# A change to a kernel

A Trainium2 kernel in raw Bass. Each change is traced through the code before it is run; then its result is given, and at the end why.

## The inputs

From the reference program:

~~~python
D_MODEL = 1024
BATCH = 1
SEQ = 256
DEPTH = 2
CHUNK = 64
HEAD_DIM = 64
SB_HEADS = 4
SB_WIDTH = SB_HEADS * HEAD_DIM
SB_BLOCK = 128
POOL_WINDOWS = (2, 4, 8, 16)
N_POOL_GROUPS = len(POOL_WINDOWS)
POOL_GROUP = 64
POOL_WIDTH = N_POOL_GROUPS * POOL_GROUP
SW_Q_HEADS = 8
SW_KV_HEADS = 2
SW_GROUP = SW_Q_HEADS // SW_KV_HEADS
SW_WINDOW = 128
SW_WINDOW_CHUNKS = SW_WINDOW // CHUNK
SW_Q_WIDTH = SW_Q_HEADS * HEAD_DIM
SW_KV_WIDTH = SW_KV_HEADS * HEAD_DIM
ROPE_THETA = 10000.0
IN_SPLITS = (SB_WIDTH, SB_WIDTH, SB_WIDTH, POOL_WIDTH, SW_Q_WIDTH, SW_KV_WIDTH, SW_KV_WIDTH)
IN_COLS = sum(IN_SPLITS)
SPLIT_POINTS = tuple(int(v) for v in np.cumsum(IN_SPLITS)[:-1])
N_BRANCH = 3
D_FF = 2816
N_EXPERTS = 8
TOP_K = 2
D_FF_EXPERT = 3584
MOE_BLOCK = 256
N_DENSE = (DEPTH + 1) // 2
N_MOE = DEPTH // 2
LN_EPS = 1e-5
DEEPNORM_ALPHA = (2 * DEPTH) ** 0.25
DEEPNORM_BETA = (8 * DEPTH) ** -0.25
kernel_name = 'hybrid_streaming_sb_pool_swa_moe_trunk'
~~~

The reference program's inputs, by name, type and shape:

~~~text
x: float32 [1, 256, 1024]
c: float32 [1, 1024]
w_mod_mix: float32 [2, 1024, 3072]
b_mod_mix: float32 [2, 3072]
w_in: float32 [2, 1024, 1792]
w_pool: float32 [2, 4, 64, 64]
pool_scale: float32 [2, 256]
sinks: float32 [2, 8]
w_gate: float32 [2, 1024, 3072]
w_branch_a: float32 [2, 256, 1024]
w_branch_b: float32 [2, 256, 1024]
w_branch_c: float32 [2, 512, 1024]
w_out: float32 [2, 1024, 1024]
ln_mix_g: float32 [2, 1024]
ln_mix_b: float32 [2, 1024]
w_mod_ffn: float32 [2, 1024, 3072]
b_mod_ffn: float32 [2, 3072]
ffn_w1: float32 [1, 1024, 2816]
ffn_w3: float32 [1, 1024, 2816]
ffn_w2: float32 [1, 2816, 1024]
w_router: float32 [1, 1024, 8]
b_router: float32 [1, 8]
exp_w1: float32 [1, 8, 1024, 3584]
exp_w3: float32 [1, 8, 1024, 3584]
exp_w2: float32 [1, 8, 3584, 1024]
ln_ffn_g: float32 [2, 1024]
ln_ffn_b: float32 [2, 1024]
~~~

## The kernel

This version passes the check below. Parts that the changes do not touch are left out, as marked.

~~~python
from contextlib import ExitStack
import numpy as np
import concourse.bass as bass
from concourse import mybir
F32 = mybir.dt.float32
F32R = mybir.dt.float32r
I32 = mybir.dt.int32
ALU = mybir.AluOpType
ACT = mybir.ActivationFunctionType
AX_X = mybir.AxisListType.X
P = 128
D = 1024
KD = D // P
SEQ = 256
TT = SEQ // P
# ... lines 16 to 22 left out
D_FF, D_FFE, EXPERTS = 2816, 3584, 8
# ... lines 24 to 27 left out
BANK = 512
# ... lines 29 to 33 left out
C_BAND = 4 * P
# ... lines 35 to 109 left out
MIX = Stretch(mix_stream(), raw=SPLIT)
# ... lines 111 to 113 left out
EXPERT = Stretch(_expert)
assert EXPERT.n % RING == 0
NP = len(EXPERT_PANELS)
# ... lines 117 to 120 left out
PANEL_PIECES = 6
assert PANEL_PIECES % RING == 0 and PANEL_PIECES % SPLIT == 0
LAYER_PIECES = MIX.n_used + DENSE.n_used
# ... lines 124 to 141 left out
def trunk(nc, I, consts, out):
    with ExitStack() as ctx:
        def sb(name, shape, dt=F32, scope=ctx):
            return scope.enter_context(nc.sbuf_tensor(name, shape, dt))
# ... lines 146 to 151 left out
        hbuf = sb("hbuf", [P, TT, D])
# ... lines 153 to 189 left out
        h_lo = sb("h_lo", [P, TT, D], F32R, scope=ffn)
        h_hi = sb("h_hi", [P, TT, D], F32R, scope=ffn)
        yacc = sb("yacc", [P, TT, D], scope=ffn)
# ... lines 193 to 199 left out
        place = sb("place", [P, 2, SEQ], scope=ffn)
# ... lines 201 to 206 left out
        ps = ctx.enter_context(nc.psum_tensor("ps", [P, 8, BANK], F32))
# ... lines 208 to 257 left out
        pick_ready, place_sent, place_ready = sem("pick_ready"), sem("place_sent"), sem("place_ready")
        gathered_hi = [sem(f"gathered_hi{b}") for b in range(2)]
        gathered_lo = [sem(f"gathered_lo{b}") for b in range(2)]
        xg_hi_ready = [sem(f"xg_hi_ready{b}") for b in range(2)]
        xg_lo_ready = [sem(f"xg_lo_ready{b}") for b in range(2)]
        y_act, y_dve, scattered, added = sem("y_act"), sem("y_dve"), sem("scattered"), sem("added")
# ... lines 264 to 266 left out
        def bank(b, n=BANK):
            return ps[:, b, 0:n]
        @block.sync
        def _(sp):
            sp.sem_inc(piece_used, RING)
            sp.sem_inc(split_used, SPLIT)
# ... lines 273 to 336 left out
        def _(gp):
# ... lines 338 to 353 left out
            for layer in range(DEPTH):
# ... lines 355 to 363 left out
                gp.sem_inc(acc_free, 1)
# ... lines 365 to 373 left out
                else:
                    gp.wait_ge(x_ready, 4)
                    nc.gpsimd.memset(yacc[:, :, :], 0.0).then_inc(yacc_zero, 1)
                    nc.gpsimd.memset(zeros[:, :].bitcast(F32), 0.0).then_inc(zeros_set, 1)
                    for b in range(2):
                        gp.wait_ge(gathered_lo[b], EXPERTS)
                    ln_rows(I["ln_ffn_g"][1], I["ln_ffn_b"][1])
        @block.scalar
        def _(act):
# ... lines 383 to 405 left out
            def keep_turned(sub, t, held):
                for c in range(2):
                    act.wait_ge(hT_sent, sub * 4 + 2 * t + c + 1)
                    A(actT_raw[:, 4 * c:4 * c + 4, t * P:(t + 1) * P],
                      bank(held + 2 * t + c).rearrange("p (k q) -> p k q", k=4), ACT.Copy).then_inc(hT_raw_ready, 1)
            def turned_h(sub, t, held):
                keep_turned(sub, t, held)
                act.wait_ge(hT_raw_ready, sub * 4 + 2 * t + 2)
                for c in range(2):
                    at = (slice(None), slice(4 * c, 4 * c + 4), slice(t * P, (t + 1) * P))
                    A(actT_hi[at], actT_raw[at], ACT.Copy).then_inc(hT_hi_ready, 1)
# ... lines 417 to 424 left out
            def route_norms(sub, n, held, ahead):
                def high_h(t):
                    A(h_hi[:, t, :], hbuf[:, t, :], ACT.Copy).then_inc(hh_ready, 1)
# ... lines 428 to 446 left out
            for layer in range(DEPTH):
# ... lines 448 to 455 left out
                def probs_T(t):
                    act.wait_ge(pT_sent, layer * 2 + t + 1)
                    A(probT[:, :, :], ps[:, 4:6, :].rearrange("p b (i q) -> p (b i) q", q=P), ACT.Copy).then_inc(pT_ready, 1)
                def yc_out(t):
                    act.wait_ge(yc_sent, layer * 2 + t + 1)
                    A(yT[:, 4:8, t * P:(t + 1) * P], bank(6).rearrange("p (i q) -> p i q", q=P), ACT.Copy).then_inc(yc_ready, 1)
                def after(j):
                    if j in (1, 3, 5):
                        used(j)
                        n = j // 2
                        for t in range(TT):
                            A(proj[:, t, n * BANK:(n + 1) * BANK], bank(2 * t + n % 2), ACT.Copy).then_inc(proj_ready, 1)
# ... lines 468 to 472 left out
                    if j == 5:
                        act.wait_ge(z_sent, layer + 1)
                        A(z[:, 0:1024], ps[:, 4:6, :].rearrange("p b q -> p (b q)"), ACT.Copy)
                        A(z[:, 1024:1536].rearrange("p (b q) -> p b q", b=2), ps[:, 6:8, 0:256], ACT.Copy).then_inc(z_ready, 1)
                        act.wait_ge(z_ready, layer + 1)
                        chain.step(A(soft, z[:, :], ACT.Abs))
                    if j == 6:
                        used(j)
                        for t in range(TT):
# ... lines 482 to 484 left out
                            A(proj[:, t, VC:PROJ], bank(2 * t + 1)[:, P:2 * P], ACT.Copy).then_inc(proj_ready, 1)
# ... lines 486 to 491 left out
                    if j == 11:
# ... lines 493 to 497 left out
                        A(yT[:, 0:2, :], bank(7).rearrange("p (k q) -> p k q", k=2), ACT.Copy).then_inc(ya_ready, 1)
                    if j == 12:
                        act.wait_ge(pool_sent, layer + 1)
                        A(proj[:, :, QA:KA], bank(7).rearrange("p (k q) -> p k q", k=2), ACT.Copy).then_inc(pooled_ready, 1)
                        A(v_even[0:HD, :], proj[0:HD, 1, VC:PROJ], ACT.Copy)
                        A(v_even[HD:P, :], proj[HD:P, 0, VC:PROJ], ACT.Copy).then_inc(v_ready, 1)
# ... lines 504 to 519 left out
                    if j >= 8 and j % 2 == 0 and j <= 18:
                        used(j)
                        g = (j - 8) // 2
                        for t in range(TT):
                            A(gates[:, t, g * BANK:(g + 1) * BANK], bank(2 * t + g % 2), ACT.Sigmoid).then_inc(gate_ready, 1)
                    if j == 17:
# ... lines 526 to 528 left out
                        A(actT_hi[:, 0:4, :], yT[:, 0:4, :], ACT.Copy).then_inc(yT_hi_ready, 1)
                    if j == 19:
                        act.wait_ge(yc_ready, layer * 2 + 2)
                        A(actT_hi[:, 4:8, :], yT[:, 4:8, :], ACT.Copy).then_inc(yT_hi_ready, 1)
# ... lines 533 to 536 left out
                def merged_T(n):
                    act.wait_ge(mT_sent, layer * 2 + n + 1)
                    A(actT_hi[:, 4 * n:4 * n + 4, :].rearrange("p k (t q) -> p t k q", t=TT),
                      ps[:, 2 - 2 * n:4 - 2 * n, :].rearrange("p t (k q) -> p t k q", k=4), ACT.Copy).then_inc(mT_hi_ready, 1)
# ... lines 541 to 549 left out
                def panel_events(stretch, panels, split_base, panel0, blocks):
                    first_b = {stretch.split_no[i]: p[1] for i, p in enumerate(stretch.pieces) if p[0] == "B" and p[2] == 0}
                    last = {(p[0], p[1]): stretch.split_no[i] for i, p in enumerate(stretch.pieces) if p[0] != "mod"}
                    last = {v: k for k, v in last.items()}
                    last_turn = stretch.split_no[stretch.pieces.index(("C", len(panels) - 2, last_turn_after(panels)))]
                    def gT_part(p):
                        act.wait_ge(gT_sent, panel0 + p + 1)
                        w = panels[p]
                        for b in range(blocks):
                            ins = A(gT_parts(p, panels)[0][:, b, 0:w // P, :], ps[:, HW1 + 2 * b, 0:w].rearrange("p (c q) -> p c q", q=P), ACT.Copy)
                        ins.then_inc(gT_hi_ready, 1)
                    def after(j):
                        kind, p = last.get(j, ("", 0))
                        if kind == "A":
# ... lines 564 to 567 left out
                            for b in range(blocks):
# ... lines 569 to 577 left out
                           panel_events(DENSE, DENSE_PANELS, MIX.n_split, 0, 2))
                    norms(2, 6, 0)
                else:
                    act.wait_ge(gap_ready, 1)
                    A(rs[:, 4], rs[:, 3], ACT.Exp).then_inc(e2_ready, 1)
                    act.wait_ge(counts_ready, 1)
# ... lines 584 to 593 stand in the diff
                        def expert(blocks, packed=False, few=False):
                            whole = 1 if packed else blocks
                            def round_at(i, loads, done):
                                act.wait_ge(raw_loaded[i % RING], loads + (moe_loads[i % RING] + (i // RING + 1) * 16))
                                act.wait_ge(split_used, done + i + 1)
                                nc.scalar.copy(w_hi[:, i % SPLIT, :], w_raw[:, i % RING, :]).then_inc(split_hi, 1)
                            def gate_of(a_last, done, panel, fold_no, first=False):
# ... lines 601 to 603 left out
                                if packed:
                                    A(fold[:, 0, :], ps[HALF_P:P, HW1 + 2, :], ACT.Copy).then_inc(fold_copied, 1)
# ... lines 606 to 611 left out
                            def fold_up(b_last, done):
                                act.wait_ge(split_used, done + (b_last + 1 + SPLIT))
                                A(fold[:, 1, :], ps[HALF_P:P, HW3 + 2, :], ACT.Copy).then_inc(fold_copied, 1)
                            def gT_part(turned):
                                act.wait_ge(gT_sent, turned)
                                for b in range(blocks):
                                    n = HALF_P if few or b and packed else P
                                    ins = A(gT_hi[:, b, :, 0:n], ps[:, HW1 + 2 * b, :].rearrange("p (c q) -> p c q", q=P)[:, :, 0:n], ACT.Copy)
                                ins.then_inc(gT_hi_ready, 1)
                            def places():
                                act.wait_ge(place_sent, e + 1)
                                ins = A(place[:, 0:blocks, :], ps[:, 0, 0:blocks * SEQ].rearrange("p (b q) -> p b q", q=SEQ), ACT.Copy)
                                if packed or few:
                                    half = blocks - 1
                                    ins.then_inc(place_copied, 1)
                                    act.wait_ge(place_copied, e + 1)
                                    ins = A(place[HALF_P:P, half, :], ps[0:HALF_P, 0, half * SEQ:(half + 1) * SEQ], ACT.Copy)
                                else:
                                    act.sem_inc(place_copied, 1)
                                ins.then_inc(place_ready, 1)
                            loads0, done0 = act.snap(e * EXPERT.landed[0]), act.snap(e * EXPERT.n_split + moe_splits)
                            panel_0, fold_0 = act.snap(e * NP + moe_panels), act.snap(e * FOLDS)
                            if blocks == 2:
                                gathered_rows(1, e + 1)
                            else:
                                act.sem_inc(xg_hi_ready[1], 1)
                            if not packed:
                                act.sem_inc(fold_copied, FOLDS)
                            round_at(3, loads0, done0)
                            gate_of(1, done0, panel_0, fold_0, first=True)
                            round_at(4, loads0, done0)
                            places()
                            round_at(5, loads0, done0)
                            if packed:
                                fold_up(3, done0)
                            round_at(6, loads0, done0)
                            def panel(loads, done, at, folds, last):
                                round_at(7, loads, done)
                                gate_of(5, done, at, folds)
                                round_at(8, loads, done)
                                gT_part(at)
                                round_at(9, loads, done)
                                if packed:
                                    fold_up(7, done)
                                if last:
                                    return
                                for i in (10, 11, 12):
                                    round_at(i, loads, done)
                            with act.Fori(1, NP - 1) as p:
                                panel(act.snap(loads0 + (p - 1) * 16), act.snap(done0 + (p - 1) * PANEL_PIECES),
                                      act.snap(panel_0 + p), act.snap(fold_0 + 2 * p), False)
                            ahead = (NP - 2) * PANEL_PIECES
                            loads6, done6 = act.snap(loads0 + (NP - 2) * 16), act.snap(done0 + ahead)
                            panel(loads6, done6, panel_0 + (NP - 1), fold_0 + 2 * (NP - 1), True)
                            round_at(10, loads6, done6)
                            round_at(11, loads6, done6)
                            def tail(last):
# ... lines 669 to 680 stand in the diff
                                tail(False)
                            with act.Else():
                                tail(True)
                        with act.If(count > P):
                            with act.If(count > P + HALF_P):
                                expert(2)
                            with act.Else():
                                expert(2, packed=True)
                        with act.Else():
                            with act.If(count > HALF_P):
                                expert(1)
                            with act.Else():
# ... lines 693 to 696 left out
        def _(dve):
# ... lines 698 to 740 left out
            def statistics(chain, src, t):
# ... lines 742 to 746 left out
                TS(veps[:, t:t + 1], mv[:, t, 1:2], EPS, None, ALU.add).then_inc(var_ready, 1)
# ... lines 748 to 762 left out
            def modulate(chain, t, free):
# ... lines 764 to 766 left out
                for c, part in enumerate(halves(t)):
                    STT(part, part, rstd[:, t:t + 1], bank(free + c), ALU.mult, ALU.add).then_inc(h_ready, 1)
            def rest_of_turned(sub, t, met, count):
                dve.wait_ge(hT_hi_ready, sub * 4 + 2 * t + 2)
                dve.wait_ge(met, count)
# ... lines 772 to 774 left out
            def norms(chain, sub, n, free, f, f_done, n_ln):
# ... lines 776 to 788 left out
                dve.sem_inc(rows_read, 1)
# ... lines 790 to 796 left out
                dve.sem_inc(x_ready, 1)
            def route_norms(chain, sub, n, free, f, f_done, n_ln):
# ... lines 799 to 801 left out
                dve.sem_inc(first_read, 1)
# ... lines 803 to 809 left out
                dve.sem_inc(rows_read, 1)
# ... lines 811 to 819 left out
                dve.sem_inc(x_ready, 1)
            dve.wait_ge(x_loaded, 16)
            dve.sem_inc(x_ready, 1)
# ... lines 823 to 825 left out
            dve.sem_inc(added, 4)
# ... lines 827 to 835 left out
            for layer in range(DEPTH):
# ... lines 837 to 849 left out
                def rotate(t):
# ... lines 851 to 859 left out
                    TTn(v, ta, tb, ALU.add).then_inc(rope_ready, 1)
# ... lines 861 to 886 left out
                def after(j):
# ... lines 888 to 932 left out
                    if j in (22, 23):
                        n = j - 22
                        dve.wait_ge(mT_hi_ready, layer * 2 + n + 1)
                        part = (slice(None), slice(4 * n, 4 * n + 4), slice(None))
                        TTn(actT_lo[part].rearrange("p k (t q) -> p t k q", t=TT),
                            ps[:, 2 - 2 * n:4 - 2 * n, :].rearrange("p t (k q) -> p t k q", k=4),
                            actT_hi[part].bitcast(F32).rearrange("p k (t q) -> p t k q", t=TT), ALU.subtract).then_inc(mT_lo_ready, 1)
                    if j in (21, 22):
# ... lines 941 to 943 left out
                        for t in range(TT):
                            TTn(hbuf[:, t, n * BANK:(n + 1) * BANK], gate_columns(n, 0, t), gate_columns(n, 2, t), ALU.add).then_inc(merged_ready, 1)
                def yT_rest(c):
                    dve.wait_ge(yT_hi_ready, layer * 2 + c + 1)
                    part = (slice(None), slice(4 * c, 4 * c + 4), slice(None))
                    TTn(actT_lo[part], yT[part], actT_hi[part].bitcast(F32), ALU.subtract).then_inc(yT_lo_ready, 1)
# ... lines 950 to 957 left out
                def panel_events(stretch, panels, split_base, panel0, blocks):
                    first_b = {stretch.split_no[i]: p[1] for i, p in enumerate(stretch.pieces) if p[0] == "B" and p[2] == 0}
                    last = {(p[0], p[1]): stretch.split_no[i] for i, p in enumerate(stretch.pieces) if p[0] != "mod"}
                    last = {v: k for k, v in last.items()}
# ... lines 962 to 991 left out
                else:
                    chain = Chain(dve, dve_ffn, DVE_DENSE_STEPS)
                    step = chain.step
                    def low_h(t):
                        dve.wait_ge(hh_ready, t + 1)
                        TTn(h_lo[:, t, :], hbuf[:, t, :], h_hi[:, t, :].bitcast(F32), ALU.subtract).then_inc(hl_ready, 1)
                    low_h(0)
                    rest_of_piece(EXPERT, 0, sbase + MIX.n_split)
                    wide = [P, TT, EXPERTS]
                    number = iota[:, 0:EXPERTS].unsqueeze(1).broadcast_to(wide)
# ... lines 1002 to 1004 left out
                    step(TTn(logit, ps[:, LOGITS, 0:16].rearrange("p (t e) -> p t e", t=TT), b_rt[:, :].unsqueeze(1).broadcast_to(wide), ALU.add))
                    def largest(values, m, is_it):
                        step(RED(m, values, AX_X, ALU.max))
                        step(TTn(tmp, values, m.broadcast_to(wide), ALU.not_equal))
                        step(STT(tmp, tmp, 64.0, number, ALU.mult, ALU.add))
# ... lines 1010 to 1012 left out
                    step(STT(rest, is1, -1e38, logit, ALU.mult, ALU.add))
                    largest(rest, m2, is2)
                    TTn(sel, is1, is2, ALU.add).then_inc(sel_ready, 1)
                    TTn(gap, m2, m1, ALU.subtract).then_inc(gap_ready, 1)
                    dve.wait_ge(e2_ready, 1)
                    step(TS(w2, e2, 1.0, None, ALU.add))
# ... lines 1019 to 1022 left out
                    nc.vector.memset(wsel[:, :, EXPERTS:], 0.0)
                    nc.vector.memset(posm[:, :, EXPERTS:], -1.0)
                    step(TTn(wsel[:, :, 0:EXPERTS], tmp, is2, ALU.add))
                    low_h(1)
                    dve.wait_ge(pos_sent, 1)
                    step(STT(pos, ps[:, ROUTE + 1, 0:16].rearrange("p (t e) -> p t e", t=TT), 1.0, sel, ALU.add, ALU.mult))
                    step(TS(posm[:, :, 0:EXPERTS], pos, -1.0, None, ALU.add))
                    nc.vector.tensor_copy(counts_i[:, 0:EXPERTS], ps[:, ROUTE + 1, 16:24]).then_inc(counts_ready, 1)
                    dve.wait_ge(counts_ready, 1)
                    moe_splits = LAYER_SPLITS + MIX.n_split
                    def pick_tokens(e):
                        for t in range(TT):
                            at = posm[:, t, bass.ds(e, 1)]
                            TS(pick[:, t, :], iota, at, None, ALU.is_equal)
# ... lines 1037 to 1046 stand in the diff
                    gathered_rows(0, 1)
                    dve.wait_ge(yacc_zero, 1)
                    with nc.Fori(0, EXPERTS, engines=[dve.engine], hint_back_edge=True, head_slot={dve.engine: 0}) as e:
                        count = dve.value_load(counts_i[0:1, bass.ds(e, 1)], min_val=0, max_val=SEQ)
                        def expert(blocks, packed=False, few=False):
                            whole = 1 if packed else blocks
# ... lines 1053 to 1056 left out
                            def fold_add(m, fold_no):
                                dve.wait_ge(fold_copied, fold_no + (m + 1))
                                TTn(fold[:, m, :], fold[:, m, :], ps[0:HALF_P, (HW1, HW3)[m] + 2, :], ALU.add).then_inc(fold_added, 1)
# ... lines 1060 to 1070 left out
                            def gT_part(turned):
# ... lines 1072 to 1075 left out
                                if packed or few:
                                    half = blocks - 1
# ... lines 1078 to 1080 left out
                            done0 = dve.snap(e * EXPERT.n_split + moe_splits)
                            panel_0, fold_0 = dve.snap(e * NP + moe_panels), dve.snap(e * FOLDS)
                            if blocks == 2:
                                gathered_rows(1, e + 1)
                            else:
                                dve.sem_inc(xg_lo_ready[1], 1)
                            if not packed:
                                dve.sem_inc(fold_added, FOLDS)
                                dve.sem_inc(packed_ready, 1)
                            else:
                                dve.wait_ge(xg_hi_ready[1], e + 1)
                                dve.wait_ge(xg_lo_ready[1], e + 1)
                                nc.vector.tensor_copy(actT_hi[:, :, P + HALF_P:2 * P], actT_lo[:, :, P:P + HALF_P].bitcast(F32)).then_inc(packed_ready, 1)
# ... lines 1094 to 1099 stand in the diff
                            rest_at(6, done0)
                            def panel(done, at, folds, last):
                                rest_at(7, done)
                                if packed:
                                    fold_add(0, folds)
                                rest_at(8, done)
# ... lines 1106 to 1108 left out
                                if last:
# ... lines 1110 to 1112 left out
                            with dve.Fori(1, NP - 1) as p:
                                panel(dve.snap(done0 + (p - 1) * PANEL_PIECES), dve.snap(panel_0 + p), dve.snap(fold_0 + 2 * p), False)
                            pick_tokens(e + 1)
                            done6 = dve.snap(done0 + (NP - 2) * PANEL_PIECES)
                            panel(done6, panel_0 + (NP - 1), fold_0 + 2 * (NP - 1), True)
                            rest_at(10, done6)
                            rest_at(11, done6)
                            def tail(last):
# ... lines 1121 to 1126 stand in the diff
                                    ins = nc.vector.tensor_copy(hbuf[:, b, BANK:D], bank(2 * b + 1))
# ... lines 1128 to 1139 stand in the diff
                                tail(True)
                        with dve.If(count > P):
                            with dve.If(count > P + HALF_P):
                                expert(2)
                            with dve.Else():
                                expert(2, packed=True)
                        with dve.Else():
                            with dve.If(count > HALF_P):
# ... lines 1148 to 1153 stand in the diff
                    for t in range(TT):
                        residual(chain, lambda t, c: yacc[:, t, c * BANK:(c + 1) * BANK], t)
                        statistics(chain, hbuf, t)
                    for t in range(TT):
                        inverse_std(chain, 15 + t, t)
                        layer_norm(chain, t).then_inc(x_ready, 1)
                    assert chain.n == DVE_ROUTE_STEPS, chain.n
        @block.tensor
        def _(pe):
            MM, TR = nc.tensor.matmul, nc.tensor.transpose
            def product(to, hi, lo, w_h, w_l, first, last):
                MM(to, hi, w_h, start=first, stop=False)
                MM(to, hi, w_l, start=False, stop=False)
                return MM(to, lo, w_h, start=False, stop=last)
            def packed_product(to, packed, _, w_h, w_l, first, last):
                MM(to, packed, w_h, start=first, stop=False)
                return MM(to, packed, w_l, start=False, stop=last)
            def raw_product(to, k, t, slot, at, width, first, last):
                return MM(to, actT_raw[:, k, t * P:(t + 1) * P], w_raw[:, slot, at * width:(at + 1) * width], start=first, stop=last)
# ... lines 1173 to 1175 left out
            def h_transposed(sub, t, first_bank):
                for c in range(2):
                    pe.wait_ge(h_ready, sub * 4 + 2 * t + c + 1)
                    for k in range(4):
                        ins = TR(ps[:, first_bank + c, k * P:(k + 1) * P], hbuf[:, t, (4 * c + k) * P:(4 * c + k + 1) * P], ident)
                    ins.then_inc(hT_sent, 1)
            def send_modulation(free):
                for q in range(4):
                    ins = MM(bank(free + q), ones, mod_acc[:, q * BANK:(q + 1) * BANK], start=True, stop=True)
# ... lines 1185 to 1191 left out
            def stay_busy(products, free, at=C_BAND, n=BANK):
                for _ in range(products):
                    MM(bank(free, n), ident, cst[:, at:at + n], start=True, stop=True)
# ... lines 1195 to 1209 left out
            for layer in range(DEPTH):
# ... lines 1211 to 1227 left out
                def suffix_sums():
# ... lines 1229 to 1233 left out
                    MM(bank(6), tri, soft[:, 1024:1536], start=True, stop=True).then_inc(suffix_sent, 1)
# ... lines 1235 to 1427 left out
                def swiglu(stretch, panels, piece_base, panel0, blocks):
# ... lines 1429 to 1434 left out
                    def up(j, kind, h, width, b):
                        ks = range(4 * h, 4 * h + 4) if width == BANK else range(KD)
                        for k in ks:
                            ins = product(bank({"A": HW1, "B": HW3}[kind] + 2 * b, width), *chunk(k, b), *split_piece(j, k - ks[0], 0, width),
                                          k == 0, k == KD - 1)
                        return ins
# ... lines 1441 to 1464 left out
                    for i, (kind, p, *rest) in enumerate(stretch.pieces):
# ... lines 1466 to 1485 left out
                        else:
# ... lines 1487 to 1499 left out
                            for b in range(blocks):
# ... lines 1501 to 1508 left out
                else:
                    def logits(t):
                        for c in range(2):
                            pe.wait_ge(hT_raw_ready, 12 + 2 * t + c + 1)
                            for k in range(4 * c, 4 * c + 4):
                                ins = MM(ps[:, LOGITS, t * EXPERTS:(t + 1) * EXPERTS], actT_raw[:, k, t * P:(t + 1) * P], w_rt[:, k, :],
# ... lines 1515 to 1518 left out
                    stay_busy(5, 5)
                    second_tile(3, 4)
                    logits(1).then_inc(logits_sent, 1)
                    stay_busy(3, 3)
# ... lines 1523 to 1525 left out
                    MM(to[:, 0:8], past, sel[:, 0, :], start=True, stop=True)
                    MM(to[:, 8:16], past, sel[:, 1, :], start=True, stop=False)
                    MM(to[:, 8:16], ones, sel[:, 0, :], start=False, stop=True)
                    MM(to[:, 16:24], ones, sel[:, 0, :], start=True, stop=False)
                    MM(to[:, 16:24], ones, sel[:, 1, :], start=False, stop=True).then_inc(pos_sent, 1)
                    stay_busy(2, 3)
# ... lines 1532 to 1547 stand in the diff
                        pe.wait_ge(xg_lo_ready[0], e + 1)
                        with pe.If(count > P):
                            gather(1, e + 1)
                        with pe.Else():
                            pe.sem_inc(gathered_hi[1], 1)
                            pe.sem_inc(gathered_lo[1], 1)
                        def expert(blocks, packed=False, few=False):
                            if blocks == 2:
                                pe.wait_ge(xg_hi_ready[1], e + 1)
                                pe.wait_ge(xg_lo_ready[1], e + 1)
                            if packed:
                                pe.wait_ge(packed_ready, e + 1)
                            def turn_places():
                                pe.wait_ge(added, e * 4 + 4)
                                for b in range(blocks):
                                    for t in range(TT):
                                        ins = TR(ps[:, 0, b * SEQ + t * P:b * SEQ + (t + 1) * P], pick_w[:, t, b * P:(b + 1) * P], ident)
# ... lines 1565 to 1567 left out
                            def turn(gates):
                                pe.wait_ge(gated_ready, gates)
                                for b in range(blocks):
# ... lines 1571 to 1574 left out
                            def up(i, kind, h, done, between=None):
                                pe.wait_ge(piece_used, done + (i + 1 + RING))
                                for b in range(blocks):
                                    for k in range(4 * h, 4 * h + 4):
                                        ins = multiply(b)(bank({"A": HW1, "B": HW3}[kind] + 2 * b), *chunk(k, b),
                                                          *split_piece(i, k % 4, 0, BANK), k == 0, k == KD - 1)
                                    if b == blocks - 1:
                                        ins.then_inc(split_used, 1)
                                    if between and b == 0:
                                        between()
                            def open_sums():
                                pe.wait_ge(place_ready, e + 1)
                                for n in range(2 * blocks):
                                    MM(bank(n), zeros[:, 0:P], zeros[:, :], start=True, stop=False)
                            def down(i, h, done, closes=False):
                                pe.wait_ge(piece_used, done + (i + 1 + RING))
                                for b in range(blocks):
                                    for c in range(2):
                                        k = 2 * h + c
                                        for n in range(2):
                                            ins = (packed_product if few else multiply(b))(bank(2 * b + n), gT_hi[:, b, k, :], gT_lo[:, b, k, :], *split_piece(i, c, n * BANK, D),
                                                              False, closes and k == 3)
                                ins.then_inc(split_used, 1)
                            def gT_landed(turned):
                                pe.wait_ge(gT_hi_ready, turned)
                                pe.wait_ge(gT_lo_ready, turned)
                            done0 = pe.snap(e * EXPERT.n + (MOD0.n + LAYER_PIECES + MIX.n_used))
# ... lines 1602 to 1609 stand in the diff
                                def turn_previous():
                                    pe.wait_ge(silu_ready, at + 1)
                                    turn(at)
                                pe.wait_ge(silu_ready, at)
                                up(4, "A", 0, done)
                                up(5, "A", 1, done)
                                pe.wait_ge(gated_ready, at)
                                up(6, "B", 0, done, turn_previous)
                                up(7, "B", 1, done)
                                gT_landed(at)
                                down(8, 0, done)
                                down(9, 1, done)
# ... lines 1622 to 1640 stand in the diff
                            with pe.Else():
                                expert(1)
                        with pe.Else():
                            with pe.If(count <= P + HALF_P):
# ... lines 1645 to 1657 stand in the diff
def kernel(**inputs):
    import numpy as _np
    import concourse.bacc as _bacc
    from concourse import mybir as _mybir
    from concourse.bass_utils import run_bass_kernel_spmd as _run
    nc = _bacc.Bacc("TRN2", target_bir_lowering=False, num_devices=1)
# ... lines 1664 to 1671 left out
    out = nc.dram_tensor("out_dram", (1, SEQ, D), _mybir.dt.float32, kind="ExternalOutput").ap()
# ... lines 1673 to 1675 left out
~~~

## The check

Each version is built for the chip and then run in the instruction-level simulator with its race detector on. The run must end, and the outputs must be finite and agree with the reference within bounds. A version can fail by a data race, a semaphore race, a deadlock, NaN or inf, wrong values, a read of memory that it has not written, or a refusal by the build. The simulator fills memory that was never written with NaN and refuses most reads of bytes that still belong to an earlier tile.

## Change 1, to the kernel above

~~~diff
--- before.py
+++ after.py
@@ -584,10 +584,10 @@
                     moe_loads = [MOD0.landed[s] + 2 * MIX.landed[s] + DENSE.landed[s] for s in range(RING)]
                     moe_splits = LAYER_SPLITS + MIX.n_split
                     moe_panels = len(DENSE_PANELS)
-                    def gathered_rows(b, n):
+                    def gathered_rows(b, n, first_bank=4):
                         act.wait_ge(gathered_hi[b], n)
                         A(actT_hi[:, :, b * P:(b + 1) * P],
-                          ps[:, 4:6, :].rearrange("p c (k q) -> p (c k) q", q=P), ACT.Copy).then_inc(xg_hi_ready[b], 1)
+                          ps[:, first_bank:first_bank + 2, :].rearrange("p c (k q) -> p (c k) q", q=P), ACT.Copy).then_inc(xg_hi_ready[b], 1)
                     gathered_rows(0, 1)
                     with nc.Fori(0, EXPERTS, engines=[act.engine], hint_back_edge=True, head_slot={act.engine: 0}) as e:
                         count = act.value_load(counts_i[0:1, bass.ds(e, 1)], min_val=0, max_val=SEQ)
@@ -669,12 +669,16 @@
                                 gT_part(panel_0 + NP)
                                 if not last:
                                     round_at(12, loads6, done6)
+                                    if blocks == 1:
+                                        gathered_rows(0, e + 2, 6)
                                     round_at(13, loads6, done6)
+                                    if blocks == 1:
+                                        round_at(14, loads6, done6)
                                 act.wait_ge(split_used, done0 + (EXPERT.n_split + SPLIT))
                                 for b in range(blocks):
                                     ins = A(hbuf[:, b, 0:BANK], bank(2 * b), ACT.Copy)
                                 ins.then_inc(y_act, 1)
-                                if not last:
+                                if not last and blocks == 2:
                                     round_at(14, loads6, done6)
                                     gathered_rows(0, e + 2)
                             with act.If(e < EXPERTS - 1):
@@ -1037,10 +1041,16 @@
                             ins = TS(pick_w[:, t, :], iota, at, wsel[:, t, bass.ds(e, 1)], ALU.is_equal, ALU.mult)
                         ins.then_inc(pick_ready, 1)
                     moe_panels = len(DENSE_PANELS)
-                    def gathered_rows(b, n):
+                    def gathered_rows(b, n, first_bank=6):
                         dve.wait_ge(gathered_lo[b], n)
                         nc.vector.tensor_copy(actT_lo[:, :, b * P:(b + 1) * P],
-                                              ps[:, 6:8, :].rearrange("p c (k q) -> p (c k) q", q=P)).then_inc(xg_lo_ready[b], 1)
+                                              ps[:, first_bank:first_bank + 2, :].rearrange("p c (k q) -> p (c k) q", q=P)).then_inc(xg_lo_ready[b], 1)
+                    def add_rows(experts):
+                        for t in range(TT):
+                            for c in range(2):
+                                dve.wait_ge(scattered, experts * 4 + (2 * t + c + 1))
+                                part = yacc[:, t, c * BANK:(c + 1) * BANK]
+                                TTn(part, part, bank(2 * t + c), ALU.add).then_inc(added, 1)
                     pick_tokens(0)
                     rest_of_piece(EXPERT, 1, sbase + MIX.n_split)
                     rest_of_piece(EXPERT, 2, sbase + MIX.n_split)
@@ -1094,6 +1104,8 @@
                             rest_at(3, done0)
                             if packed:
                                 fold_add(0, fold_0)
+                            with dve.If(e > 0):
+                                add_rows(e)
                             rest_at(4, done0)
                             rest_at(5, done0)
                             gate_of(3, done0, panel_0, fold_0)
@@ -1121,6 +1133,8 @@
                                 gT_part(panel_0 + NP)
                                 if not last:
                                     rest_at(12, done6)
+                                    if blocks == 1:
+                                        gathered_rows(0, e + 2, 2)
                                     rest_at(13, done6)
                                 dve.wait_ge(split_used, done0 + (EXPERT.n_split + SPLIT))
                                 for b in range(blocks):
@@ -1128,12 +1142,8 @@
                                 ins.then_inc(y_dve, 1)
                                 if not last:
                                     rest_at(14, done6)
-                                    gathered_rows(0, e + 2)
-                                for t in range(TT):
-                                    for c in range(2):
-                                        dve.wait_ge(scattered, e * 4 + 2 * t + c + 1)
-                                        part = yacc[:, t, c * BANK:(c + 1) * BANK]
-                                        TTn(part, part, bank(2 * t + c), ALU.add).then_inc(added, 1)
+                                    if blocks == 2:
+                                        gathered_rows(0, e + 2)
                             with dve.If(e < EXPERTS - 1):
                                 tail(False)
                             with dve.Else():
@@ -1148,6 +1158,7 @@
                                 expert(1)
                             with dve.Else():
                                 expert(1, few=True)
+                    add_rows(EXPERTS)
                     dve.wait_ge(added, 4 * EXPERTS + 4)
                     dve.wait_ge(ln_loaded, 128)
                     dve.wait_ge(gate1_ready, 4)
@@ -1532,16 +1543,34 @@
                     pe.wait_ge(hh_ready, TT)
                     pe.wait_ge(hl_ready, TT)
                     pe.wait_ge(counts_ready, 1)
-                    def gather(b, n):
-                        for part, first_bank, signal in ((h_hi, 4, gathered_hi), (h_lo, 6, gathered_lo)):
+                    def gather(b, n, hi_bank=4, lo_bank=6):
+                        for part, first_bank, signal in ((h_hi, hi_bank, gathered_hi), (h_lo, lo_bank, gathered_lo)):
                             for k in range(KD):
                                 to = ps[:, first_bank + k // 4, (k % 4) * P:(k % 4 + 1) * P]
                                 for t in range(TT):
                                     ins = MM(to, part[:, t, k * P:(k + 1) * P], pick[:, t, b * P:(b + 1) * P], start=t == 0, stop=t == 1)
                             ins.then_inc(signal[b], 1)
+                    def scatter(blocks, experts):
+                        pe.wait_ge(y_act, experts)
+                        pe.wait_ge(y_dve, experts)
+                        for t in range(TT):
+                            for c in range(2):
+                                for b in range(blocks):
+                                    ins = MM(bank(2 * t + c), place[:, b, t * P:(t + 1) * P], hbuf[:, b, c * BANK:(c + 1) * BANK],
+                                             start=b == 0, stop=b == blocks - 1)
+                                ins.then_inc(scattered, 1)
+                    def scatter_rows(experts):
+                        with pe.If(rows_before <= P):
+                            scatter(1, experts)
+                        with pe.Else():
+                            scatter(2, experts)
                     pe.wait_ge(zeros_set, 1)
                     pe.wait_ge(pick_ready, 1)
                     gather(0, 1)
+                    pe.sem_inc(scattered, 4)
+                    rows_reg = nc.alloc_registers("rows_before", engines=[pe.engine])
+                    nc.regs_mov(rows_reg, 0)
+                    rows_before = nc.snap(rows_reg, min_val=0, max_val=SEQ)
                     with nc.Fori(0, EXPERTS, engines=[pe.engine], hint_back_edge=True) as e:
                         count = pe.value_load(counts_i[0:1, bass.ds(e, 1)], min_val=0, max_val=SEQ)
                         pe.wait_ge(xg_hi_ready[0], e + 1)
@@ -1602,8 +1631,10 @@
                             panel_0 = pe.snap(e * NP + len(DENSE_PANELS))
                             up(0, "A", 0, done0)
                             up(1, "A", 1, done0)
+                            with pe.If(e > 0):
+                                scatter_rows(e)
+                            up(2, "B", 0, done0)
                             turn_places()
-                            up(2, "B", 0, done0)
                             up(3, "B", 1, done0)
                             open_sums()
                             def panel(done, at):
@@ -1622,19 +1653,20 @@
                             with pe.Fori(1, NP) as p:
                                 panel(pe.snap(done0 + (p - 1) * PANEL_PIECES), pe.snap(panel_0 + p))
                             turn(panel_0 + NP)
+                            if blocks == 1:
+                                with pe.If(e < EXPERTS - 1):
+                                    pe.wait_ge(pick_ready, e + 2)
+                                    gather(0, e + 2, 6, 2)
+                                with pe.Else():
+                                    stay_busy(3, 6)
                             gT_landed(panel_0 + NP)
                             done6 = pe.snap(done0 + (NP - 2) * PANEL_PIECES)
                             down(10, 0, done6)
                             down(11, 1, done6, closes=True)
-                        def scatter(blocks):
-                            pe.wait_ge(y_act, e + 1)
-                            pe.wait_ge(y_dve, e + 1)
-                            for t in range(TT):
-                                for c in range(2):
-                                    for b in range(blocks):
-                                        ins = MM(bank(2 * t + c), place[:, b, t * P:(t + 1) * P], hbuf[:, b, c * BANK:(c + 1) * BANK],
-                                                 start=b == 0, stop=b == blocks - 1)
-                                    ins.then_inc(scattered, 1)
+                            if blocks == 2:
+                                with pe.If(e < EXPERTS - 1):
+                                    pe.wait_ge(pick_ready, e + 2)
+                                    gather(0, e + 2)
                         with pe.If(count <= P):
                             with pe.If(count <= HALF_P):
                                 expert(1, few=True)
@@ -1645,13 +1677,8 @@
                                 expert(2, packed=True)
                             with pe.Else():
                                 expert(2)
-                        with pe.If(e < EXPERTS - 1):
-                            pe.wait_ge(pick_ready, e + 2)
-                            gather(0, e + 2)
-                        with pe.If(count <= P):
-                            scatter(1)
-                        with pe.Else():
-                            scatter(2)
+                        nc.regs_mov(rows_reg, count)
+                    scatter_rows(EXPERTS)
 _INS = ['x', 'c', 'w_mod_mix', 'b_mod_mix', 'w_in', 'w_pool', 'pool_scale', 'sinks', 'w_gate', 'w_branch_a',
         'w_branch_b', 'w_branch_c', 'w_out', 'ln_mix_g', 'ln_mix_b', 'w_mod_ffn', 'b_mod_ffn', 'ffn_w1', 'ffn_w3',
         'ffn_w2', 'w_router', 'b_router', 'exp_w1', 'exp_w3', 'exp_w2', 'ln_ffn_g', 'ln_ffn_b']
~~~

### Trace

1. Hunks in order.
 - ACT `gathered_rows` gains `first_bank=4`.
 - ACT tail: with `blocks == 1`, the copy from bank 6 and `round_at(14)` move before the y drain.
 - DVE `gathered_rows` gains `first_bank=6`; `add_rows(experts)` is new and touches `scattered`, `yacc`, banks 0 to 3 and `added`.
 - DVE expert: `If(e > 0): add_rows(e)` after `rest_at(3)`.
 - DVE tail: copy from bank 2 when `blocks == 1`; the old add loop is removed.
 - DVE after the loop: `add_rows(EXPERTS)`.
 - PE: `gather` takes banks; `scatter` moves before the loop and takes `experts`; `scatter_rows`, `scattered += 4`, and register `rows_reg` with value `rows_before` are new.
 - PE expert: scatter of the previous expert after `up(1)`; `up(2)` precedes `turn_places()`.
 - PE end: gather moves inside `expert`, to banks 6,7 and 2,3 for one block; `regs_mov(rows_reg, count)`; a last `scatter_rows(EXPERTS)`.

2. Does `scattered` count right? `pe.sem_inc(scattered, 4)` gives 4. In trip e=1 the scatter of expert 0 raises it 5..8, and `add_rows(1)` waits `1*4 + (2t+c+1)` = 5..8. Trip e=4: three scatters have run, so 16, and the fourth gives 17..20, matching the waits. After the loop seven scatters give 32; the eighth gives 33..36, and `add_rows(8)` waits 33..36. They agree.

3. `added`: DVE starts it at 4. `turn_places` waits `e*4 + 4`. At e=0 that is 4. At e=1 `add_rows(1)` brings 8, as waited; at e=7, 32. After the loop `4 * EXPERTS + 4` = 36 is met by the last `add_rows`.

4. Can PE, DVE and ACT block each other at an expert's start? PE: up 0, up 1, scatter, up 2, `turn_places`, up 3. Scatter waits `y_act` and `y_dve` for e, both issued in the previous tails. `up(2)` needs piece 2, which `round_at(14)` and `rest_at(14)` of that tail make. ACT then runs round 3, the gate of piece 1, round 4, `places()`. `places()` needs `place_sent`, hence `added`, hence `add_rows`, which follows `rest_at(3)` and, when packed, a fold that ACT copied in its first gate. Nothing in that chain needs `places()`; `up(2)` comes before `turn_places`, so round 5 later has its slot. No cycle.

5. Tail, one block. PE waits `pick_ready >= e + 2`. `pick_tokens(0)` gives 1 and `pick_tokens(e + 1)` gives e+2, and DVE runs the latter before its last panel. ACT reaches `gathered_rows(0, e + 2, 6)` after `round_at(12)`. That round waits `split_used` at `done6 + 13`; with SPLIT of 3, as the equality of the round-14 wait and the final wait suggests, it asks for piece 9, which `down(9)` in the last `Fori` trip used. The gather precedes `gT_landed` and `down(10)`, and ACT and DVE issue their `gT_part` before their gathered copies, so neither side holds the other.

6. ACT `round_at(14)` now precedes the one-block y drain. Its wait is for the last piece, issued by `down(11, closes=True)`, which needs nothing from the y drain. Closed.

7. PSUM banks. HW1 and HW3 are defined in left-out lines; gathers at 4..7 and sums at 0..3 suggest 4 and 5. For one block, y takes 0 and 1, and the turned gates take HW1. The early gather writes hi to 6,7 and lo to 2,3. Last readers of 2,3: `add_rows(e)`, which PE passed through `pe.wait_ge(added, e * 4 + 4)`. Last readers of 6,7: the head waits on `xg_hi_ready[0]` and `xg_lo_ready[0]`, so those are over too. The copied banks match: ACT 6, DVE 2. The next scatter writes 2,3 only after the head wait `xg_lo_ready[0], e + 1`. No two engines meet on a bank.

8. Two blocks: the gather goes to 4..7 after `gT_landed` and the down products; ACT reads 4, DVE 6, the defaults. All three engines choose by the same `blocks`. Agreed.

9. `actT_hi` and `actT_lo` columns 0:P are rewritten while expert e still has `down` work. Their last readers are `up` products in the `Fori` panels, issued before the gather. The Trainium skill's TensorE page says MATMULs start and complete in program order, so the gathered count covers those reads.

10. `place` and `hbuf` are now read one expert later. `places()` rewrites `place` after `place_sent`, which a transpose issued after the scatter raises; that order covers the reads. ACT rewrites `hbuf` after the same wait. DVE rewrites it after `add_rows(e)` has waited on all four scatter counts. The residual after the loop follows `add_rows(EXPERTS)`. All ordered.

11. Legality. `scatter` keeps its operands and dtypes; `add_rows` takes one PSUM and one SBUF input, within the PSUM page's limit of one PSUM tensor input per VectorE instruction. `stay_busy(3, 6)` writes bank 6 in the last expert with no reader left. Fine.

12. Which value selects `scatter(1)` or `scatter(2)`? The old code tested `count <= P` in the same trip. The new lines are `nc.regs_mov(rows_reg, 0)`, then `rows_before = nc.snap(rows_reg, min_val=0, max_val=SEQ)`, once, before the `Fori`. Later `nc.regs_mov(rows_reg, count)` rewrites the register at the end of each trip. Does `rows_before` follow? A snap takes a register's value at the point where it stands, and a value held from before a rewrite goes stale. No snap follows the rewrite: `scatter_rows` tests the same `rows_before` each time.

13. Read as a snapshot, trip 0 leaves `rows_reg` at, say, 150, while `rows_before` is 0. In trip 1 `rows_before <= P` holds and `scatter(1, 1)` runs. It multiplies only `place[:, 0]` and `hbuf[:, 0]`; the 22 rows in block 1 never reach `yacc`. Semaphore counts stay right, since both branches raise `scattered` by 4, so nothing hangs or races. All bytes read are written and finite. The tokens placed in block 1 lose one expert's contribution.

14. Does a count exceed 128? The mean is 256*2/8 = 64. The kernel carries a packed form for 129 to 192 and a full form above, so such counts are provided for; the routing data are not printed. With all counts at most 128 the stale zero would choose correctly by accident.

15. Weighing. Semaphores, banks and buffer lifetimes close. The fault in view is the single `snap` before the loop, giving wrong but finite rows wherever an expert has more than 128 tokens. It rests on snap copying the register and on the routing. If snap instead leaves the value tied to the register, the version would pass, its riskiest new access being the early gather into banks 2 and 3, closed by `pe.wait_ge(added, e * 4 + 4)`. The forecast leans towards wrong values, with real doubt.

Verdict before the run: it gives wrong values (chance of passing: 47 in 100).

### Result

The version passed the check.

## Why change 1 passed

A near version was refused by the build:

~~~text
negative_wait: it waits on a semaphore against a negative constant, or a register that may be negative, for which a chip waits for ever: leave such a wait out: ['DVE_tmp_3285', 'DVE_tmp_3289', 'DVE_tmp_3293', 'DVE_tmp_3484', 'DVE_tmp_3488', 'DVE_tmp_3492', 'DVE_tmp_3703', 'DVE_tmp_3707', 'DVE_tmp_3711', 'DVE_tmp_3885', 'DVE_tmp_3889', 'DVE_tmp_3893']
[cut]
~~~

From that version to this one:

~~~diff
--- before.py
+++ after.py
@@ -1049,5 +1049,5 @@
                         for t in range(TT):
                             for c in range(2):
-                                dve.wait_ge(scattered, experts * 4 + (2 * t + c - 3))
+                                dve.wait_ge(scattered, experts * 4 + (2 * t + c + 1))
                                 part = yacc[:, t, c * BANK:(c + 1) * BANK]
                                 TTn(part, part, bank(2 * t + c), ALU.add).then_inc(added, 1)
@@ -1568,4 +1568,5 @@
                     pe.wait_ge(pick_ready, 1)
                     gather(0, 1)
+                    pe.sem_inc(scattered, 4)
                     rows_reg = nc.alloc_registers("rows_before", engines=[pe.engine])
                     nc.regs_mov(rows_reg, 0)
~~~

The message names the rule: a wait may not use a register value that may be negative. In the near version `experts * 4 + (2 * t + c - 3)` has the constants -3, -2, -1 and 0. `add_rows(e)` takes `e` from a `Fori` starting at 0, so three of the four waits can be negative by range. Three waits in each of four `expert` forms make the twelve `DVE_tmp` names. `add_rows(EXPERTS)` starts at 29 and is likely not among them.

The guard `with dve.If(e > 0)` excludes e = 0 at run time, where the smallest executed wait would be 1; the build evidently did not use that. So the refusal likely concerns range only; a chip run of it was not run.

The passing version writes `+ 1`, so the smallest range value is 1, and `pe.sem_inc(scattered, 4)` pays for it: expert 0's scatter gives 5 to 8, as `add_rows(1)` waits; the last gives 33 to 36, as `add_rows(8)` waits. Changing one line alone would break the count.

The new early gather into banks 2 and 3 is held by `pe.wait_ge(added, e * 4 + 4)`, the copies by the head's `xg_hi_ready[0]` and `xg_lo_ready[0]` waits. The pass leaves open whether `rows_before` follows its register or no tested count exceeded 128.

The trace in hindsight. Step 12 made a claim that nothing printed supports and that the pass does not settle, and step 13 built the forecast on it. It quoted `rows_before = nc.snap(rows_reg, min_val=0, max_val=SEQ)` and took the snap for a frozen copy of 0. Nothing printed says that; staleness is stated of a value built straight from a register, not of a snapped one. The declared range of 0 to `SEQ`, on a register just set to 0, together with `nc.regs_mov(rows_reg, count)` and the `Else` arm, points to a value meant to be read after each rewrite. That is evidence of intent, not proof. Step 14 saw that counts of at most 128 would hide a frozen 0, with a mean of 64, yet the forecast still leaned to wrong values.

Steps 2 and 3 counted `scattered` and `added` correctly, but did not ask why the 4 is preloaded: without it the constants that match the count fall below zero, as in the near version. Step 5's SPLIT of 3 was inferred, not shown. Steps 7 to 10 close the real bank and buffer risks.

To carry over. When a wait on a loop-indexed semaphore count is moved to the following trip, check its smallest value over the index's whole range, since a run-time guard may not narrow it for the build, and check that any preload matches the shifted constants.
